# A change to a kernel

A Trainium2 kernel in raw Bass. Each change is traced through the code before it is run; then its result is given, and at the end why.

## The inputs

From the reference program:

~~~python
D_MODEL = 1024
BATCH = 1
SEQ = 1024
DEPTH = 1
DEC_BATCH = 8
DEC_SEQ = 1
PAST_LEN = 512
PAGE_SIZE = 128
D_MIX = D_MODEL
D_GROUP = D_MIX // 4
HEAD_DIM = D_GROUP // 4
H_FOX = D_GROUP // HEAD_DIM
H_NSA = D_GROUP // HEAD_DIM
G_NSA = 2
H_MEM = D_GROUP // HEAD_DIM
D_FOX = H_FOX * HEAD_DIM
D_NSA = H_NSA * HEAD_DIM
D_POOL = D_GROUP
D_MEMX = H_MEM * HEAD_DIM
KV_NSA = G_NSA * HEAD_DIM
POOL_WINDOWS = (2, 4, 8, 16)
N_POOL_GROUPS = len(POOL_WINDOWS)
POOL_GW = D_POOL // N_POOL_GROUPS
POOL_BUF = max(POOL_WINDOWS) - 1
N_MEM = 256
NSA_BLOCK = 64
NSA_TOPN = 16
NSA_WINDOW = 512
NSA_CMP_HID = 256
Q_BLOCK = 128
FGT_BIAS_MEAN = 3.0
RMS_EPS = 1e-6
NEG_INF = -1e30
FORCE_SCORE = 1e4
D_IN = 3 * D_FOX + H_FOX + D_NSA + 6 * KV_NSA + 3 * H_NSA + D_POOL + D_MEMX + D_MIX
kernel_name = "hymba_fox_nsa_pool_decoder_step"
F32 = jnp.float32
_drawn_inputs = setup_inputs
def setup_inputs(seed: int = 0) -> dict:
    key = jax.random.key(seed)
    k = jax.random.split(key, 24)
    n_pages = PAST_LEN // PAGE_SIZE
    n_used = DEC_BATCH * n_pages
    n_phys = n_used + max(1, n_used // 4)
    w_buf = min(NSA_WINDOW, PAST_LEN)
    def nrm(kk, shape, s=1.0):
        return s * jax.random.normal(kk, shape, F32)
    return {
        "x_prompt": nrm(k[0], (BATCH, SEQ, D_MODEL)),
        "x_sample": nrm(k[1], (DEC_BATCH, DEC_SEQ, D_MODEL)),
        "cache_fox_kv": nrm(k[2], (DEPTH, n_phys, PAGE_SIZE, 2, H_FOX, HEAD_DIM)),
        "cache_fox_lf": jax.nn.log_sigmoid(FGT_BIAS_MEAN + nrm(k[3], (DEPTH, n_phys, PAGE_SIZE, H_FOX))),
        "cache_nsa_kv": nrm(k[4], (DEPTH, n_phys, PAGE_SIZE, 4, G_NSA, HEAD_DIM)),
        "state_nsa_win": nrm(k[5], (DEPTH, DEC_BATCH, w_buf, 2, G_NSA, HEAD_DIM)),
        "state_pool": nrm(k[6], (DEPTH, DEC_BATCH, POOL_BUF, D_POOL)),
        "cache_mem_kv": nrm(k[7], (DEPTH, DEC_BATCH, N_MEM, 2, H_MEM, HEAD_DIM)),
        "page_table": jax.random.permutation(k[8], n_phys)[:n_used].reshape(DEC_BATCH, n_pages).astype(jnp.int32),
        "mem_prompt": nrm(k[9], (BATCH, N_MEM, D_MODEL)),
        "norm_g": 1.0 + nrm(k[10], (DEPTH, D_MODEL), 0.05),
        "w_in": nrm(k[11], (DEPTH, D_MODEL, D_IN), D_MODEL ** -0.5),
        "b_fgt": FGT_BIAS_MEAN + nrm(k[12], (DEPTH, H_FOX), 0.5),
        "nsa_pe": nrm(k[13], (DEPTH, 2, NSA_BLOCK, HEAD_DIM), 0.1),
        "nsa_w1": nrm(k[14], (DEPTH, 2, NSA_BLOCK * HEAD_DIM, NSA_CMP_HID), (NSA_BLOCK * HEAD_DIM) ** -0.5),
        "nsa_w2": nrm(k[15], (DEPTH, 2, NSA_CMP_HID, HEAD_DIM), (NSA_CMP_HID / 2.0) ** -0.5),
        "pool_w": nrm(k[16], (DEPTH, N_POOL_GROUPS, POOL_GW, POOL_GW), POOL_GW ** -0.5),
        "pool_scale": 1.0 + nrm(k[17], (DEPTH, D_POOL), 0.1),
        "w_mem_kv": nrm(k[18], (DEPTH, D_MODEL, 2 * D_MEMX), D_MODEL ** -0.5),
        "w_out": nrm(k[19], (DEPTH, D_MIX, D_MODEL), D_MIX ** -0.5),
        "final_g": 1.0 + nrm(k[20], (D_MODEL,), 0.05),
    }
def setup_inputs(seed=0):
    import zlib
    import numpy as np
    out = dict(_drawn_inputs(seed))
    spreads = {}
    factors = {'cache_fox_lf': 4.847, 'nsa_pe': 4.883}
    for name, (base, spread) in spreads.items():
        noise = np.random.default_rng([zlib.crc32(name.encode()), seed]).standard_normal(out[name].shape)
        drawn = base * np.exp(spread * noise) if base else spread * noise
        out[name] = jnp.asarray(drawn.astype(out[name].dtype))
    for name, factor in factors.items():
        out[name] = (out[name] * factor).astype(out[name].dtype)
    return out
~~~

## The kernel

This version passes the check below. Parts that the changes do not touch are left out, as marked.

~~~python
from contextlib import ExitStack
import concourse.bass as bass
from concourse import mybir
F32 = mybir.dt.float32
F32R = mybir.dt.float32r
BF16 = mybir.dt.bfloat16
I32 = mybir.dt.int32
ALU = mybir.AluOpType
ACT = mybir.ActivationFunctionType
AX = mybir.AxisListType
P = 128
D = 1024
KC = D // P
# ... lines 14 to 32 left out
R_PROMPT = 2 * NCB
R_ALL = R_PROMPT + 2 * NB * SCB
NJ = BLK // 2
C_FOXQ, C_FOXK, C_FOXV, C_F = 0, 256, 512, 768
C_NSAQ, C_NSAKV, C_G, C_POOL, C_MEMQ, C_Z = 772, 1028, 1796, 1808, 2064, 2320
TILES = [("memq", 0, C_MEMQ), ("memq", 1, C_MEMQ + 128),
         ("foxk", 0, C_FOXK), ("memk", 0, 0), ("memv", 0, 256), ("foxk", 1, C_FOXK + 128),
         ("memk", 1, 128), ("memv", 1, 384), ("gate", 0, C_F),
         ("foxv", 0, C_FOXV), ("foxv", 1, C_FOXV + 128), ("foxq", 0, C_FOXQ), ("foxq", 1, C_FOXQ + 128),
         ("kc", 0, C_NSAKV), ("nsaq", 0, C_NSAQ), ("vc", 0, C_NSAKV + 128), ("nsaq", 1, C_NSAQ + 128),
         ("ks", 0, C_NSAKV + 256), ("vs", 0, C_NSAKV + 384), ("vw", 0, C_NSAKV + 640), ("kw", 0, C_NSAKV + 512),
         ("pool", 0, C_POOL), ("pool", 1, C_POOL + 128)]
TILES += [("z", j, C_Z + 128 * (0, 1, 6, 7, 2, 3, 4, 5)[j]) for j in range(8)]
NT = len(TILES)
AT = {(w, j): m for m, (w, j, _) in enumerate(TILES)}
DVE_TAKES = [sum(1 for w, _, _ in TILES[:m] if w not in ("z", "gate")) for m in range(NT + 1)]
VSI = {("foxv", 0): 0, ("foxv", 1): 1, ("kc", 0): 2, ("vc", 0): 3, ("vs", 0): 4, ("vw", 0): 5,
       ("pool", 0): 6, ("pool", 1): 7}
KNI = {"foxk": 0, "ks": 4, "kw": 6}
QNI = {"foxq": 0, "nsaq": 4, "memq": 8}
def attention_units():
    mem = [("mem", j, i2, 0, 4) for i2 in range(NQ // 2) for j in range(2)]
    fox = [("fox", j, i, 0, i + 1) for i in (3, 7, 6, 5, 4, 2, 1, 0) for j in range(2)]
    nsa = [("sel", j, i, 0, i + 1) for i in range(NQ) for j in range(2)]
    nsa += [("win", j, i, max(0, i - WIN_T), min(i, WIN_T) + 1) for i in range(NQ) for j in range(2)]
    return mem, fox, sorted(nsa, key=lambda u: (u[4] != 4, -u[4]))
MEM_U, FOX_U, NSA_U = attention_units()
UNITS = MEM_U + FOX_U + NSA_U
WIN_U = next(u for u in range(len(UNITS)) if UNITS[u][0] == "win" and UNITS[u][2] >= WIN_T)
NSA_0 = len(MEM_U) + len(FOX_U)
FOX_0 = len(MEM_U)
G0 = [0]
for _u in UNITS:
    G0.append(G0[-1] + max(2, (2 * _u[4] + 3) // 4))
def groups(u):
    n, blocks = G0[u + 1] - G0[u], 2 * UNITS[u][4]
    cuts = [(blocks * k + n - 1) // n for k in range(n + 1)]
    return [(G0[u] + k, cuts[k], cuts[k + 1] - cuts[k]) for k in range(n)]
def phase_of(u):
    return next((a, b) for a, b in PHASE if a <= u < b)
def turn_bank(u, g):
    return 4 + (g - G0[u] + (u == NSA_0)) % 3
def value_bank(u):
    two = range(u, min(u + 2, phase_of(u)[1]))
    return 7 if any(UNITS[w][4] > 4 for w in two) else 6 + (u - phase_of(u)[0]) % 2
def bank_used(u, bank):
    return max((w + 1 for w in range(phase_of(u)[0], u) if value_bank(w) == bank), default=0)
def key_parts(nk):
    return [(0, 3, 1), (3, 2, 1)] if nk == 5 else [(c, min(4, nk - c), 0) for c in range(0, nk, 4)]
STEPS = [("item", 0), ("item", 1), ("item", 2), ("item", 3), ("part", 0), ("item", 4), ("item", 5), ("part", 1),
         ("item", 6), ("part", 2), ("item", 7), ("part", 3), ("item", 8), ("part", 4), ("item", 9), ("take", 0),
         ("part", 5), ("item", 10), ("take", 1), ("project", 2), ("pe", 0), ("pair", 0), ("pair", 1), ("take", 2),
         ("project", 3), ("pair", 2), ("pair", 3), ("take", 3), ("project", 4), ("natural", 3), ("take", 4),
# ... lines 86 to 96 stand in the diff
         ("project", 17), ("pair", 12), ("pair", 13), ("pair", 14), ("pair", 15), ("take", 17),
         ("project", 18), ("natural", 17), ("compressed", 0), ("take", 18),
         ("compress", 1), ("cmp_scores", 0), ("natural", 18), ("compressed", 1),
# ... lines 100 to 106 stand in the diff
         ("project", 25), ("take", 25), ("pool_map", 1), ("sample_keys", 0), ("sample_values", 0), ("mix", 0)]
SPARE = {("forget", 0): (None, 3), ("forget", 1): (None, 4), ("natural", 18): (0, 1), ("compressed", 1): (None, 2), ("natural", 19): (3, 4)}
O_AT = {"fox": 0, "mem": 2, "sel": 4, "win": 4, "pool": 6}
CHUNK = [0, 1, 6, 7, 2, 3, 4, 5]
Q_AT = {"mem": 2, "fox": 0, "sel": 0, "win": 0}
K_AT = {"mem": 6, "fox": 4, "sel": 4, "win": 6}
PHASE = [(0, len(MEM_U)), (len(MEM_U), len(MEM_U) + len(FOX_U)), (len(MEM_U) + len(FOX_U), len(UNITS))]
ZK = AT["z", 3]
KEY_SLOT = {(i, c): 2 * i + c for i in range(4) for c in range(2)}
def score_bank(u, e):
    if u in (PHASE[0][0], PHASE[1][0], PHASE[2][0]):
# ... lines 118 to 124 stand in the diff
    return (g + 1) // 2
def odd(g):
    return g // 2
def build(nc, x_p, x_s, c_fox, c_lf, c_nsa, st_win, st_pool, c_mem, ptab, mem_p, norm_g, w_in, b_f, pe_, w1,
          w2, pool_w, pool_s, w_mem, w_out, fin_g,
          y_p, y_s, o_foxkv, o_lf, o_nsakv, o_nsawin, o_pool, o_memkv, o_foxkv_s, o_lf_s, o_nsakv_s, o_win_s,
          o_pool_s):
    with ExitStack() as ctx:
        def sb(name, shape, dt=F32):
            return ctx.enter_context(nc.sbuf_tensor(name, shape, dt))
        def twin(name, shape):
            with nc.sbuf_tensor(name, shape, F32R) as same_bytes:
                return same_bytes
        def sem(name):
            return ctx.enter_context(nc.semaphore(name))
        ctx.enter_context(nc.allow_non_contiguous_dma(reason="small strided rows"))
        forget_rows = nc.dram_tensor("forget_rows", [H, T], F32, kind="Internal")
        HH = sb("HH", [P, KC * TT], F32R)
        HL = sb("HL", [P, KC * TT], F32R)
        WR = sb("WR", [P, 2, KC, P])
        WH = sb("WH", [P, 2, KC, P], F32R)
        WL = sb("WL", [P, 2, KC, P], F32R)
        AUGR = twin("AUGR", [P, 8, TT])
        AUG = sb("AUG", [P, 8, TT])
        XTR = twin("XTR", [P, TT])
        XT = sb("XT", [P, TT])
        NAT = sb("NAT", [P, NQ * 512])
        VW = sb("VW", [P, NQ * P])
        KWR = twin("KWR", [P, 4 * P])
        KW = sb("KW", [P, 4 * P])
        with nc.sbuf_tensor("MR", [P, 2, KC, NMEM], F32R) as mem_rows:
            mth, mtl = mem_rows[:, 0, :, :], mem_rows[:, 1, :, :]
        PPR = twin("PR", [P, 4 * 1024])
        PP = sb("PP", [P, 4 * 1024])
        OBR = twin("OBR", [P, 4096 + NJ * (R_ALL + 1)])
        OB = sb("OB", [P, 4096 + NJ * (R_ALL + 1)])
        ident = sb("ident", [P, P])
        identr = sb("identr", [P, P], F32R)
        identb = sb("identb", [P, P], BF16)
        m_diag = sb("m_diag", [P, P], BF16)
        m_win = sb("m_win", [P, P], BF16)
        m_cmp = sb("m_cmp", [P, NQ, NCB], BF16)
        FORGET = [AUG[:, 6, 0:T], AUG[:, 7, 0:T], VW[:, :], XT[:, 0:T]]
        RAMP = OB[:, 8192:8192 + T]
        RAMPW = NAT[:, :].rearrange("p (t c) -> p t c", t=NQ)[:, 0:WIN_T + 1, 0:P]
        seen0 = sb("seen0", [P, NCB])
        lf = sb("lf", [P, NQ + 1, H])
        fga = sb("fga", [P, NQ + 1, 16])
        bfb = sb("bfb", [P, H])
        stat = sb("stat", [P, 64])
        rms = sb("rms", [P, 32])
        epsc = sb("epsc", [P, 1])
# ... lines 177 to 202 left out
        gg = NAT[:, 3072:3072 + KC * NB].rearrange("p (k b) -> p k b", k=KC)
        def gated(t):
            return gg if t == NQ else oT[:, :, t * P:(t + 1) * P]
        def part_of(x_, t):
            return x_[:, (1 - t % 2) * 1024:(2 - t % 2) * 1024].rearrange("p (k c) -> p k c", k=KC)[:, :, 0:P if t < NQ else NB]
        def products(t):
            return 8 if t < 2 else 9 if t < 5 else 10
        def sums_at(u):
            if UNITS[u][0] == "mem":
                return KW[:, u % 2 * 256:(u % 2 + 1) * 256], VW[:, 0:256]
            if UNITS[u][0] == "fox":
                return KW[:, u % 2 * P:(u % 2 + 1) * P], KW[:, 256:256 + P]
            return XT[:, u % 2 * P:(u % 2 + 1) * P], XT[:, 512:512 + P]
        def sums_twin(u):
            if UNITS[u][0] == "mem":
                return KWR[:, u % 2 * 256:(u % 2 + 1) * 256]
            return (KWR if UNITS[u][0] == "fox" else XTR)[:, u % 2 * P:(u % 2 + 1) * P]
# ... lines 220 to 226 left out
        def turned_p(u, f, n):
            c = (0 if UNITS[u][0] == "mem" else 2 * TT) + f * P
# ... lines 229 to 238 left out
        hh = HH[:, 0:KC * TT].rearrange("p (k t) -> p k t", k=KC)
        hl = HL[:, 0:KC * TT].rearrange("p (k t) -> p k t", k=KC)
# ... lines 241 to 244 left out
        oT = OB[:, 0:8192].rearrange("p (c t) -> p c t", c=KC)
# ... lines 246 to 261 left out
        PS = ctx.enter_context(nc.psum_tensor("PS", [P, 8, 512], F32))
# ... lines 263 to 277 left out
        def nat_place(what, j):
            return {"memk": (nat, P * j), "memv": (nat, 256 + P * j), "foxk": (nat, P * j),
                    "foxv": (nat, 256 + P * j), "kc": (nat, 0), "vc": (nat, P), "ks": (nat, 256),
# ... lines 281 to 286 left out
        def xt_free(eng, m, copied):
            if m in (AT["foxv", 0], AT["foxv", 1]):
                a, d = mark["natural", AT["foxv", 0]] if m == AT["foxv", 1] else mark["gates", 0]
# ... lines 290 to 307 left out
        s_wo = [sem(f"s_wo{i}") for i in range(KC)]
# ... lines 309 to 316 left out
        s_S = sem("s_S")
        s_nm = sem("s_nm")
        s_P = sem("s_P")
        s_pT = sem("s_pT")
# ... lines 321 to 326 left out
        s_on = sem("s_on")
# ... lines 328 to 415 left out
        def wo_raw(j):
            if j < 2:
                return WR[:, (NT + j) % 2, :, :]
            if j < 4:
                return PP[:, (j % 2) * 1024:(j % 2 + 1) * 1024].rearrange("p (k c) -> p k c", k=KC)
            return AUG[:, j - 1, 0:1024].rearrange("p (k c) -> p k c", k=KC)
# ... lines 422 to 424 left out
        def _(pe):
# ... lines 426 to 435 left out
                nD[0] += 1
                return bk(7)
            def spare_job(side, bank):
                (nD if side else nA)[0] += 1
                return bk(bank)
            def jobs_taken():
                pe.wait_ge(s_fA, nA[0])
                pe.wait_ge(s_fD, nD[0])
            def item(i):
                rows = NB if i == 8 else P
                if i < 9:
                    pe.wait_ge(s_xn, i + 1)
                    src = OBR[0:rows, 4096 + i % 2 * 1024:4096 + (i % 2 + 1) * 1024]
                else:
                    pe.wait_ge(s_x[i % 4], 16 * (i // 4 + 1))
                    src = OBR[:, i % 4 * 1024:(i % 4 + 1) * 1024]
                for half in range(2):
                    if i:
                        pe.wait_ge(s_lo, 2 * i - 1 + half)
                    for k in range(4):
                        last = tr(bk(6 + half)[:, k * P:k * P + rows].bitcast(F32R),
                                  src[:, (4 * half + k) * P:(4 * half + k + 1) * P], identr[0:rows, 0:rows])
                    last.then_inc(s_itT, 1)
            def passes(out, lhs, rhs, k):
                mm(out, lhs[0], rhs[0], start=(k == 0), stop=False)
                mm(out, lhs[0], rhs[1], start=False, stop=False)
                return mm(out, lhs[1], rhs[0], start=False, stop=(k == KC - 1))
            def project(m):
                what = TILES[m][0]
                s = m % 2
                pe.wait_ge(s_split, m + 1)
                if m >= 2:
                    pe.wait_ge(s_eva, m - 1)
                    pe.wait_ge(s_evd, DVE_TAKES[m - 1])
                if what in ("memk", "memv"):
                    for k in range(KC):
                        last = passes(bk(3 * s)[:, 0:NMEM], (WH[:, s, k, :], WL[:, s, k, :]),
                                      (mth[:, k, :], mtl[:, k, :]), k)
                elif what == "gate":
                    pe.wait_ge(s_gw, 1)
                    for c in range(3):
                        t = slice(c * CH, (c + 1) * CH)
                        out = bk(3 * s + c)
                        for k in range(KC):
                            if k < KC - 1:
                                mm(out[0:48, 0:CH], WH[:, s, k, 0:48], hh[:, k, t], start=(k == 0), stop=False)
                            mm(out[0:16, 0:CH], WH[:, s, k, 0:16], hl[:, k, t], start=False, stop=False)
                        last = mm(out[0:48, 0:CH], WH[:, s, KC - 1, 0:48], hh[:, KC - 1, t], start=False, stop=True)
                else:
                    for c in range(3):
                        for k in range(KC):
                            t = slice(c * CH, (c + 1) * CH)
# ... lines 488 to 500 stand in the diff
            def project_part(m, c):
                if c == 0:
                    pe.wait_ge(s_split, m + 1)
                pe.wait_ge(s_lo, (6, 12, 18)[c])
                t = slice(c * CH, (c + 1) * CH)
                for k in range(KC):
                    last = passes(bk(3 * m + c)[:, 0:CH], (WH[:, m, k, :], WL[:, m, k, :]), (hh[:, k, t], hl[:, k, t]), k)
                if c == 2:
                    last.then_inc(s_proj, 1)
            def project_chunk(m, c):
                s = m % 2
                if c == 0:
                    pe.wait_ge(s_split, m + 1)
                    taken(m - 1)
                t = slice(c * CH, (c + 1) * CH)
                for k in range(KC):
                    last = passes(bk(1 + c)[:, 0:CH], (WH[:, s, k, :], WL[:, s, k, :]), (hh[:, k, t], hl[:, k, t]), k)
                last.then_inc(s_proj if c == 2 else s_zp, 1)
            def taken(m):
                pe.wait_ge(s_eva, m + 1)
                pe.wait_ge(s_evd, DVE_TAKES[m + 1])
            def natural(m):
                what = TILES[m][0]
                taken(m)
                spare = SPARE.get(("natural", m))
                halves = {"memk": ((0,), (1,)), "memv": ((0,), (1,)), "kw": ((4, 5), (6, 7))}.get(
                    what, (range(4), range(4, 8)))
                for side, tiles in enumerate(halves):
                    out = spare_job(side, spare[side]) if spare else job_a() if side == 0 else job_d()
                    for n, t in enumerate(tiles):
                        if what == "memk":
                            last = tr(out[:, n * P:(n + 1) * P].bitcast(F32R), AUGR[:, 6 + TILES[m][1], t * P:(t + 1) * P],
                                      identr[:, :])
                        elif what == "foxk":
                            last = tr(out[:, n * P:(n + 1) * P].bitcast(F32R), AUGR[:, 4 + TILES[m][1], t * P:(t + 1) * P],
                                      identr[:, :])
                        elif what in ("ks", "kw"):
                            slot = {"ks": 4, "kw": 6}[what]
                            for a in range(2):
                                last = tr(out[:, n * P + a * DH:n * P + a * DH + DH].bitcast(F32R),
                                          AUGR[0:DH, slot + a, t * P:(t + 1) * P], identr[0:DH, 0:DH])
                        else:
                            last = tr(out[:, n * P:(n + 1) * P].bitcast(F32R), XTR[:, t * P:(t + 1) * P], identr[:, :])
                    last.then_inc(s_TA if side == 0 else s_TD, 1)
            def scores(u):
                what, j, i, k0, nk = UNITS[u]
                done = u - 2 if nk <= 4 and u and UNITS[u - 1][4] <= 4 else u - 1
                if done >= 0 and UNITS[done][0] == "mem":
                    pe.wait_ge(s_P, 2 * (done + 1))
                elif done >= 0:
                    pe.wait_ge(s_nm, 2 * (done + 1))
                q, k = AUG[:, Q_AT[what] + j, :], AUG[:, K_AT[what] + j, :]
# ... lines 553 to 557 left out
                                      q[r, (2 * i + a) * P:(2 * i + a + 1) * P], k[r, 0:NMEM], start=True, stop=True)
                    last.then_inc(s_S, 1)
                    return
                masks = {nk - 1: m_diag} if what == "fox" and i == 3 else {}
                parts = [(c, n, skip, e) for c, n, skip in key_parts(nk) for e in range(2)]
                inside = {c: [b for b in masks if c <= b < c + n] for c, n, _, _ in parts}
                for c, n, skip, e in parts:
                    r, at = slice(e * DH, (e + 1) * DH), (skip + c) % 4 * P
                    last = mm(bk(score_bank(u, e) + (skip + c) // 4)[:, at:at + n * P], q[r, i * P:(i + 1) * P],
                              k[r, (k0 + c) * P:(k0 + c + n) * P], start=True, stop=not inside[c])
                for c, n, skip, e in parts:
                    for b in inside[c]:
                        at = (skip + b) % 4 * P
                        last = mm(bk(score_bank(u, e) + (skip + b) // 4)[:, at:at + P], identb[:, :],
                                  masks[b][:, :], start=False, stop=(b == inside[c][-1]))
                last.then_inc(s_S, 1)
            def turn_p(u):
                nk = UNITS[u][4]
                for g, f0, n in groups(u):
                    if g - G0[u] == 3:
                        pe.wait_ge(s_cA if g % 2 else s_cD, even(g - 2) if g % 2 else odd(g - 2))
                    if bank_used(u, turn_bank(u, g)):
                        pe.wait_ge(s_on, bank_used(u, turn_bank(u, g)))
                    for f in range(f0, f0 + n):
                        if f % nk == 0:
                            pe.wait_ge(s_P, 2 * (u + 1) if u < phase_of(u)[0] + 2 else 2 * u + 1 + f // nk)
                        p0 = prob_slot(u) + f // nk * 1024 + f % nk * P
                        last = tr(bk(turn_bank(u, g))[:, (f - f0) * P:(f - f0 + 1) * P].bitcast(F32R), PPR[:, p0:p0 + P],
                                  identr[:, :])
                    last.then_inc(s_pT, 1)
            def weigh_v(u):
                what, j, i, k0, nk = UNITS[u]
                pe.wait_ge(s_cA, even(G0[u + 1]))
                pe.wait_ge(s_cD, odd(G0[u + 1]))
                if bank_used(u, value_bank(u)):
                    pe.wait_ge(s_on, bank_used(u, value_bank(u)))
                wide = 2 if what == "mem" else 1
                bank = value_bank(u)
                for b in range(2 if what == "mem" else nk):
                    for e in range(2):
                        h, t = 2 * j + e, k0 + b
                        v = {"fox": nat[:, t, 256 + h * DH:256 + (h + 1) * DH],
                             "mem": nat[:, t, 256 + h * DH:256 + (h + 1) * DH],
                             "sel": nat[:, t, 384 + j * DH:384 + (j + 1) * DH],
                             "win": vw[:, t, j * DH:(j + 1) * DH]}[what]
                        if what == "mem":
                            p_ = turned_p(u, 4 * e, 4).rearrange("p (a t c) -> p t a c", a=2, t=2)[:, b]
                        else:
                            p_ = turned_p(u, nk * e + b, 1)
                        mm(bk(bank)[e * DH:(e + 1) * DH, 0:wide * P], v, p_, start=(b == 0),
                           stop=(b == (1 if what == "mem" else nk - 1)))
                pe.wait_ge(s_rb, u + 1)
# ... lines 610 to 616 stand in the diff
                    taken(8)
                elif u0 == FOX_0:
                    taken(12)
                scores(u0 + 1)
                if u0 == NSA_0:
                    taken(20)
# ... lines 623 to 632 stand in the diff
                out = job_a() if n % 2 == 0 else job_d()
                pe.wait_ge(s_pair[n], 64 * (kind + 1))
                for a in range(2):
                    q = 16 * kind + 2 * n + a
                    for g in range(2):
                        for r in range(2):
                            last = mm(out[r * DH:(r + 1) * DH, (2 * g + a) * P:(2 * g + a + 1) * P],
                                      pair_slot(q)[:, r, g * DH:(g + 1) * DH], ident[:, :], start=True, stop=True)
                last.then_inc(s_TA if n % 2 == 0 else s_TD, 1)
                mark["pair", kind, n] = (s_TA, nA[0]) if n % 2 == 0 else (s_TD, nD[0])
            def pe_turn():
                pe.wait_ge(s_cst, 96)
                out = job_d()
                for kind in range(2):
                    last = tr(out[:, kind * NJ:(kind + 1) * NJ], pes[:, kind, :], ident[64:96, 64:96])
                last.then_inc(s_TD, 1)
            def compress(kind):
                a, d = mark["pair", 7 if kind == 0 else 15]
                pe.wait_ge(s_fA, a)
                pe.wait_ge(s_fD, d)
                pe.wait_ge(s_fta, kind + 1)
                pe.wait_ge(s_ftd, kind + 1)
                for c in range(8):
                    n = 8 * kind + c
                    pe.wait_ge(s_w1[n % 4], 16 * (n // 4 + 1))
                    for jj in range(4):
                        j = 4 * c + jj
                        for e in range(2):
                            last = mm(bk(3 * kind + e)[:, 0:R_ALL + 1], w1s[:, n % 4, jj, e * P:(e + 1) * P], FT[:, j, :],
                                      start=(j == 0), stop=(j == NJ - 1))
                    last.then_inc(s_w1u, 1)
            def compress_out(kind):
                pe.wait_ge(s_hs, kind + 1)
                if kind == 0:
                    out = job_a()
                    for a in range(2):
                        mm(out[0:DH, 0:R_PROMPT], W2[:, 0, a, :], HS[:, a, 0:R_PROMPT], start=(a == 0), stop=(a == 1))
                    for g in range(2):
                        c0 = R_PROMPT + g * NB * SCB
                        for a in range(2):
                            last = mm(out[g * DH:(g + 1) * DH, 64:64 + NB * SCB], W2[:, 0, a, :],
                                      HS[:, a, c0:c0 + NB * SCB], start=(a == 0), stop=(a == 1))
                    last.then_inc(s_TA, 1)
                else:
                    out = spare_job(1, SPARE["compressed", 1][1])
                    for h in range(H):
                        g = h // 2
                        for a in range(2):
                            mm(out[32 * h:32 * h + NCB, h * DH:(h + 1) * DH], HS[:, a, g * NCB:(g + 1) * NCB],
                               W2[:, 1, a, :], start=(a == 0), stop=(a == 1))
                    for g in range(2):
                        c0 = R_PROMPT + g * NB * SCB
# ... lines 685 to 688 left out
            def gates():
# ... lines 690 to 870 left out
            def mix():
                taken(NT - 1)
                for t in range(NQ + 1):
                    if t == 1:
                        values(0)
                    if 1 <= t < NB:
                        values(t)
                    if t == NB - 1:
                        values_new()
                    pe.wait_ge(s_gl, t + 1)
                    if t >= 2:
                        pe.wait_ge(s_y1, t - 1)
                    s = t % 2
                    if t == NQ:
                        for half in range(2):
                            for k in range(KC):
                                c = slice(half * 512, (half + 1) * 512)
                                both = TH[:, 1024 + k * P:1024 + k * P + 32 + NB]
                                rest = both[:, 0:NB], wol[:, CHUNK[k], c]
                                if k == KC - 1:
                                    mm(bk(half)[0:NB, :], *rest, start=False, stop=False)
                                last = mm(bk(half)[0:32 + NB, :], both, woh[:, CHUNK[k], c], start=(k == 0),
                                          stop=(k == KC - 1))
                                if k < KC - 1:
                                    mm(bk(half)[0:NB, :], *rest, start=False, stop=False)
                        last.then_inc(s_y, 1)
                        continue
                    for half in range(2):
                        if t == 0:
                            pe.wait_ge(s_wol, KC // 2 * (half + 1))
                        if t == NB - 1 and half == 1:
                            values_turn()
                        for k in range(KC):
                            g = part_of(TH, t)[:, k, :], part_of(TL, t)[:, k, :]
                            c = slice(half * 512, (half + 1) * 512)
                            last = passes(bk(2 * s + half), g, (woh[:, CHUNK[k], c], wol[:, CHUNK[k], c]), k)
                    last.then_inc(s_y, 1)
            for step, n in STEPS:
                if step == "item":
                    if n == 0:
                        pe.wait_ge(s_pc, 1)
                    item(n)
                elif step == "project":
                    if n == 3:
                        pe.wait_ge(s_lo, 22)
                    if n in (16, 19):
                        pe.wait_ge(s_hs, 1 if n == 16 else 2)
                    project(n)
                elif step == "chunk":
                    if n == 33:
                        pe.wait_ge(s_fD, mark["forget", 1][1])
                    if n == 60:
                        pe.wait_ge(s_fA, mark["natural", 18][0])
# ... lines 924 to 929 stand in the diff
                elif step == "pe":
                    pe.wait_ge(s_lo, 22)
                    pe_turn()
# ... lines 933 to 939 stand in the diff
                        pe.wait_ge(s_fA, mark["natural", 19][0])
# ... lines 941 to 946 stand in the diff
                elif step == "compress":
                    taken(14 if n == 0 else 17)
                    compress(n)
                elif step == "compressed":
                    compress_out(n)
                elif step == "cmp_scores":
                    cmp_scores()
                elif step == "cmp_turn":
                    cmp_turn()
                elif step == "cmp_out":
                    cmp_out(n)
                elif step == "pool_last":
                    pool_last()
                elif step == "pool_map":
                    pool_map(n)
                elif step == "sample_new":
                    sample_new()
                elif step == "sample_keys":
                    sample_keys()
                elif step == "sample_values":
                    sample_values()
                elif step == "mix":
                    mix()
                if step not in ("project", "chunk", "part", "gather", "take", "pool_mean"):
                    mark[step, n] = (nA[0], nD[0])
        @block.scalar
        def _(act):
            act1 = nc.scalar.activation
            nA, own = [0], [0]
            def link(ins):
                own[0] += 1
                ins.then_inc(s_a, 1)
                act.wait_ge(s_a, own[0])
            def job(bank=6):
                nA[0] += 1
                act.wait_ge(s_TA, nA[0])
                return bk(bank)
            def done(ins):
                ins.then_inc(s_fA, 1)
            def copy(out, in_, scale=None):
                if scale is None:
                    return act1(out, in_, ACT.Copy)
                return act1(out, in_, ACT.Copy, scale=scale)
            def square(i):
                rows = NB if i == 8 else P
                act.wait_ge(s_x[i % 4], 16 * (i // 4 + 1))
                if i == 0:
                    act.wait_ge(s_pc, 1)
                act1(NAT[0:rows, 3072:4096], xr[0:rows, i % 4, :], ACT.Square,
                     accum_out=rms[0:rows, i:i + 1]).then_inc(s_sq, 1)
                act.wait_ge(s_sq, i + 1)
                act1(rms[0:rows, 16 + i:17 + i], rms[0:rows, i:i + 1], ACT.Sqrt, bias=epsc[0:rows, :],
# ... lines 999 to 1005 left out
            def take(m):
# ... lines 1007 to 1012 left out
                if what == "gate":
                    act.wait_ge(s_TD, mark["natural", 7][1])
# ... lines 1015 to 1019 left out
                elif what == "memv":
                    if j:
                        act.wait_ge(s_TA, mark["natural", AT["memv", 0]][0])
                        act.wait_ge(s_TD, mark["natural", AT["memv", 0]][1])
# ... lines 1024 to 1028 left out
                elif what in KNI:
                    slot = {"foxk": 4 + j, "ks": 4, "kw": 6}[what]
# ... lines 1031 to 1059 left out
            def natural(m):
                what, j, _ = TILES[m]
                out = job(SPARE.get(("natural", m), (6, 7))[0])
# ... lines 1063 to 1066 left out
            def exps(u, heads=(0, 1)):
                for e in heads:
                    act.wait_ge(s_nm, 2 * u + e + 1)
                    if u >= 2 and UNITS[u][0] == "mem":
                        act.wait_ge(s_pT, G0[u - 1])
                    c, nk = prob_slot(u) + e * 1024, UNITS[u][4]
                    if UNITS[u][0] == "mem":
# ... lines 1074 to 1083 left out
            def take_sums(u):
                w = 2 * P if UNITS[u][0] == "mem" else P
                act.wait_ge(s_pv, u + 1)
                if u:
                    act.wait_ge(s_on, u)
                copy(sums_at(u)[1][:, 0:w], bk(value_bank(u))[:, 2 * P:2 * P + w]).then_inc(s_rt, 1)
            def attend(u0, u1):
                for u in range(u0, u1 + 2):
                    wide = u < u1 and (UNITS[u][4] > 4 or u == u0 + 1)
                    split = u0 < u < u1 and not wide and UNITS[u][0] == "mem"
                    if u0 < u < u1 and not wide:
                        exps(u, (0,) if split else (0, 1))
                    late = u0 <= u - 1 < u1 and G0[u - 1] % 2 == 0
                    if u - 2 >= u0 and not late:
                        take_sums(u - 2)
                    if u0 <= u - 1 < u1:
                        for g, f, n in groups(u - 1):
                            if g % 2 == 0:
                                act.wait_ge(s_pT, g + 1)
                                if u - 2 >= u0:
                                    act.wait_ge(s_pv, u - 1)
                                copy(turned_p(u - 1, f, n), bk(turn_bank(u - 1, g))[:, 0:n * P]).then_inc(s_cA, 1)
                                if u - 2 >= u0 and late and g == G0[u - 1]:
                                    take_sums(u - 2)
                    if u0 < u < u1 and (wide or split):
                        exps(u, (1,) if split else (0, 1))
# ... lines 1110 to 1119 left out
            for step, n in STEPS:
# ... lines 1121 to 1127 left out
                elif step == "take":
                    take(n)
                elif step == "natural":
                    natural(n)
                elif step == "pair" and n % 2 == 0:
# ... lines 1133 to 1136 left out
                elif step == "first":
                    exps(PHASE[n][0])
                elif step == "attend":
                    attend(*PHASE[n])
                elif step == "gates":
# ... lines 1142 to 1146 left out
                elif step == "gather":
# ... lines 1148 to 1237 left out
        def _(dve):
# ... lines 1239 to 1269 left out
            def take(m):
# ... lines 1271 to 1280 left out
                elif what == "memv":
                    if j:
                        dve.wait_ge(s_TA, mark["natural", AT["memv", 0]][0])
                        dve.wait_ge(s_TD, mark["natural", AT["memv", 0]][1])
# ... lines 1285 to 1289 left out
                elif what in KNI:
                    slot = {"foxk": 4 + j, "ks": 5, "kw": 7}[what]
# ... lines 1292 to 1306 left out
            def natural(m):
                what, j, _ = TILES[m]
                out = job(SPARE.get(("natural", m), (6, 7))[1])
# ... lines 1310 to 1313 left out
            def negmax(u):
                what, j, i, k0, nk = UNITS[u]
# ... lines 1316 to 1318 left out
                for e in range(2):
# ... lines 1320 to 1333 left out
                    if what == "win" and k0 + WIN_T == UNITS[u][2]:
# ... lines 1335 to 1338 left out
            def spread_sums(u):
                what, j, i, _, _ = UNITS[u]
# ... lines 1341 to 1344 left out
                if 2 <= u < NSA_0:
                    dve.wait_ge(s_pv, u - 1)
                if u >= NSA_0:
# ... lines 1348 to 1357 left out
            def norm(u):
                what, j, i, _, _ = UNITS[u]
# ... lines 1360 to 1362 left out
                if what in ("mem", "fox"):
                    v.tensor_tensor(dst, bk(value_bank(u))[:, 0:w], sums_at(u)[1], ALU.mult).then_inc(s_on, 1)
                    return
                if u - 3 >= NSA_0:
                    dve.wait_ge(s_oa, u - 2 - NSA_0)
                v.tensor_tensor(gated_part(u), bk(value_bank(u))[:, 0:P], sums_at(u)[1], ALU.mult).then_inc(s_on, 1)
            def attend(u0, u1):
                for u in range(u0, u1 + 2):
                    if u == WIN_U:
                        dve.wait_ge(s_nst, 64)
                        link(v.tensor_copy(RAMPW, RAMP[:, T - (WIN_T + 1) * P:T].rearrange("p (t c) -> p t c", c=P)))
                        link(v.tensor_tensor(RAMPW[:, 0, :], RAMPW[:, 0, :], m_win[:, :], ALU.add))
                    if u0 + 1 < u < u1:
                        negmax(u)
                    if u0 <= u - 1 < u1:
                        wide = UNITS[u - 1][4] > 4
                        if not wide:
                            spread_sums(u - 1)
                        for g, f, n in groups(u - 1):
                            if g % 2:
                                dve.wait_ge(s_pT, g + 1)
                                if u - 2 >= u0:
                                    dve.wait_ge(s_pv, u - 1)
                                v.tensor_copy(turned_p(u - 1, f, n), bk(turn_bank(u - 1, g))[:, 0:n * P]).then_inc(s_cD, 1)
                    if u == u0 + 1:
                        negmax(u)
                    if u - 2 >= u0:
                        norm(u - 2)
                    if u0 <= u - 1 < u1 and wide:
                        spread_sums(u - 1)
            def pool_mean(j):
# ... lines 1394 to 1441 left out
            def gate_lo(t):
# ... lines 1443 to 1445 left out
                low = part_of(TL, t) if t < NQ else TH[:, 1024:2048].rearrange("p (k c) -> p k c", k=KC)[:, :, 32:32 + NB]
# ... lines 1447 to 1451 left out
            for step, n in STEPS:
# ... lines 1453 to 1463 left out
                elif step == "take":
                    take(n)
# ... lines 1466 to 1469 left out
                elif step == "natural":
                    natural(n)
                elif step == "pair" and n % 2 == 1:
# ... lines 1473 to 1476 left out
                elif step == "first":
                    if n == 1:
                        dve.wait_ge(s_aug, 64)
                    negmax(PHASE[n][0])
                elif step == "attend":
                    attend(*PHASE[n])
                elif step == "gates":
# ... lines 1484 to 1517 left out
                elif step == "gather":
# ... lines 1519 to 1570 left out
                elif step == "pool_mean":
# ... lines 1572 to 1577 left out
                    pool_mean(n)
# ... lines 1579 to 1752 left out
        def _(pool):
# ... lines 1754 to 1765 left out
            ones = onesc[:, 0:1].unsqueeze(2).to_broadcast([P, KC, P])
# ... lines 1767 to 1826 left out
            for u in range(FOX_0 + 2, NSA_0):
                _, j, i, _, _ = UNITS[u]
# ... lines 1829 to 1842 left out
            def gate_spread(u):
                what, j, i, _, _ = UNITS[u]
                at, k = H + 6 * j + (1 if what == "sel" else 2), 32 + 4 * (u % 4)
                pool.wait_ge(s_rc, u - NSA_0 + 1)
                if u - 2 >= NSA_0:
# ... lines 1848 to 1851 left out
            def add_part(u):
                what, j, i, _, _ = UNITS[u]
                dst = oT[:, O_AT[what] + j, i * P:(i + 1) * P]
                pool.wait_ge(s_on, u + 1)
                if u > NSA_0:
                    pool.wait_ge(s_oa, u - NSA_0)
                g.tensor_tensor(dst, dst, gated_part(u), ALU.add).then_inc(s_oa, 1)
            pool.wait_ge(s_gate, 1)
            for u in range(NSA_0, len(UNITS) + 1):
                if u < len(UNITS):
                    gate_spread(u)
                if u > NSA_0:
# ... lines 1864 to 1871 left out
        def _(sp):
# ... lines 1873 to 1893 left out
            def load_pair(q):
# ... lines 1895 to 1897 left out
                if q == 12:
                    sp.wait_ge(s_on, PHASE[0][1])
                if q == 20:
                    sp.wait_ge(s_nst, 32)
                if q >= 28:
                    sem_, val = mark["pair", 1, (q - 28) // 2]
# ... lines 1904 to 1939 left out
            jobs_done("natural", 7)
# ... lines 1941 to 1951 left out
            for h in range(H):
                if h == 3:
                    jobs_done("natural", AT["foxv", 1])
# ... lines 1955 to 1959 left out
            sp.wait_ge(s_on, PHASE[1][1])
# ... lines 1961 to 1964 left out
            jobs_done("natural", AT["foxk", 1])
# ... lines 1966 to 1983 left out
            jobs_done("natural", 18)
            store_nat(o_nsakv[0, 0].rearrange("(t p) a g d -> p t (a g d)", p=P), nat)
            jobs_done("natural", 19)
# ... lines 1987 to 1998 left out
            jobs_done("natural", 20)
            store_nat(ow[:, :, 0, :], kw)
            sp.wait_ge(s_on, len(UNITS))
# ... lines 2002 to 2145 left out
    for i, shape in enumerate(_OUTS):
# ... lines 2147 to 2150 left out
~~~

## The check

Each version is built for the chip and then run in the instruction-level simulator with its race detector on. The run must end, and the outputs must be finite and agree with the reference within bounds. A version can fail by a data race, a semaphore race, a deadlock, NaN or inf, wrong values, a read of memory that it has not written, or a refusal by the build. The simulator fills memory that was never written with NaN and refuses most reads of bytes that still belong to an earlier tile.

## Change 1, to the kernel above

~~~diff
--- before.py
+++ after.py
@@ -86,11 +86,11 @@
          ("project", 5), ("natural", 4), ("take", 5), ("project", 6), ("pair", 4), ("pair", 5), ("take", 6),
          ("project", 7), ("natural", 6), ("take", 7), ("first", 0), ("natural", 7), ("project", 8), ("take", 8),
          ("attend", 0),
-         ("chunk", 27), ("gates", 0), ("pair", 6), ("chunk", 28), ("chunk", 29), ("take", 9),
+         ("chunk", 28), ("gates", 0), ("pair", 6), ("chunk", 29), ("take", 9),
          ("chunk", 30), ("natural", 9), ("forget", 0), ("forget", 1), ("chunk", 31), ("chunk", 32), ("take", 10),
          ("chunk", 33), ("natural", 10), ("chunk", 34), ("chunk", 35), ("take", 11),
          ("chunk", 36), ("first", 1), ("pair", 7), ("chunk", 37), ("chunk", 38), ("take", 12), ("attend", 1),
-         ("project", 13), ("natural", 2), ("natural", 5), ("take", 13), ("gather", 0),
+         ("chunk", 40), ("chunk", 41), ("natural", 2), ("natural", 5), ("take", 13), ("gather", 0),
          ("project", 14), ("natural", 13), ("take", 14),
          ("project", 15), ("take", 15), ("compress", 0), ("pair", 8), ("pair", 9), ("gather", 1),
          ("project", 16), ("pair", 10), ("pair", 11), ("natural", 15), ("take", 16),
@@ -100,7 +100,7 @@
          ("project", 19), ("cmp_turn", 0), ("take", 19),
          ("chunk", 60), ("natural", 19), ("cmp_out", 0), ("chunk", 61), ("first", 2), ("cmp_out", 1), ("chunk", 62),
          ("take", 20), ("attend", 2),
-         ("project", 21), ("natural", 20), ("take", 21), ("pool_mean", 0),
+         ("chunk", 64), ("chunk", 65), ("natural", 20), ("take", 21), ("pool_mean", 0),
          ("project", 22), ("take", 22), ("pool_mean", 1),
          ("project", 23), ("pool_last", 0), ("pool_map", 0), ("take", 23),
          ("project", 24), ("take", 24), ("sample_new", 0),
@@ -118,7 +118,7 @@
         return 4 + e
     if u == PHASE[2][0] + 1:
         return 3 + e
-    return 2 * e + (u % 2 if UNITS[u][4] <= 4 else 0)
+    return 2 * e + ((u + 1) % 2 if UNITS[u][4] <= 4 else 0)
 def prob_slot(u):
     return u % 2 * 2048
 def even(g):
@@ -488,13 +488,13 @@
                             last = passes(bk(3 * s + c)[:, 0:CH], (WH[:, s, k, :], WL[:, s, k, :]),
                                           (hh[:, k, t], hl[:, k, t]), k)
                 last.then_inc(s_proj, 1)
-            def chunk(m, c):
+            def chunk(m, c, ks=range(KC)):
                 s = m % 2
-                if c == 0:
+                if c == 0 and ks[0] == 0:
                     pe.wait_ge(s_split, m + 1)
                     taken(m - 2)
                 t = slice(c * CH, (c + 1) * CH)
-                for k in range(KC):
+                for k in ks:
                     last = passes(bk(3 * s + c)[:, 0:CH], (WH[:, s, k, :], WL[:, s, k, :]), (hh[:, k, t], hl[:, k, t]), k)
                 if c == 2:
                     last.then_inc(s_proj, 1)
@@ -610,7 +610,7 @@
                 for a in range(wide):
                     last = tr(bk(bank)[:, (2 + a) * P:(3 + a) * P].bitcast(F32R), sums_twin(u)[:, a * P:(a + 1) * P], identr[:, :])
                 last.then_inc(s_pv, 1)
-            def attend(u0, u1):
+            def attend(u0, u1, beside):
                 jobs_taken()
                 turn_p(u0)
                 if u0 == 0:
@@ -623,10 +623,12 @@
                 for u in range(u0 + 2, u1 + 2):
                     if u < u1:
                         scores(u)
+                    else:
+                        chunk(beside, 0, range(0, 3) if u == u1 else range(3, 6))
                     weigh_v(u - 2)
                     if u - 1 < u1:
                         turn_p(u - 1)
-                pe.wait_ge(s_on, u1)
+                chunk(beside, 0, range(6, KC))
                 pe.wait_ge(s_cA, even(G0[u1]))
                 pe.wait_ge(s_cD, odd(G0[u1]))
             def pair_job(n, kind):
@@ -924,6 +926,8 @@
                         pe.wait_ge(s_fD, mark["compressed", 1][1])
                     chunk(n // 3, n % 3)
                 elif step == "natural":
+                    if n in (2, 20):
+                        pe.wait_ge(s_on, PHASE[1 if n == 2 else 2][1])
                     natural(n)
                 elif step == "part":
                     project_part(n % 2, n // 2)
@@ -933,7 +937,7 @@
                 elif step == "pair":
                     pair_job(n % 8, n // 8)
                 elif step == "attend":
-                    attend(*PHASE[n])
+                    attend(*PHASE[n], (9, 13, 21)[n])
                 elif step == "first":
                     taken((6, 11, 19)[n])
                     if n == 2:
@@ -941,6 +945,7 @@
                         pe.wait_ge(s_fD, mark["natural", 19][1])
                     scores(PHASE[n][0])
                 elif step == "gates":
+                    pe.wait_ge(s_on, PHASE[0][1])
                     gates()
                 elif step == "forget":
                     forget_t(n)
~~~

### Trace

1. The hunks in order.
 - STEPS, first hunk: chunk 27 goes, chunk 28 moves ahead of gates, and ("project", 13) becomes chunks 40 and 41.
 - STEPS, second hunk: ("project", 21) becomes chunks 64 and 65.
 - `score_bank`: the parity of the ordinary units turns from `u % 2` to `(u + 1) % 2`, which touches PSUM banks 0 to 3.
 - `chunk`: takes a range `ks`, and its opening waits run only when `ks[0] == 0`.
 - PE `attend`: takes `beside` and issues that tile's chunk 0 in three pieces during the last two trips. The closing `pe.wait_ge(s_on, u1)` goes.
 - `natural` 2 and 20 and `gates` gain a wait on `s_on`; the `attend` step passes 9, 13 or 21.

2. Unit numbers. With T = 1024, NQ is 8. MEM_U has 8 units (0–7), FOX_U 16 (8–23) and NSA_U 32 (24–55), so PHASE is (0,8), (8,24), (24,56). The sort key `(u[4] != 4, -u[4])` puts the nk = 4 NSA units first: sel i=3 for both j, then win i=3 for both j, where `min(i, WIN_T) + 1` is 4 with a 512 window. Units 24 to 27 therefore all have nk = 4, and nk = 8 follows at 28.

3. Chunk arithmetic. 28 and 29 are (9,1) and (9,2); 40 and 41 are (13,1) and (13,2); 64 and 65 are (21,1) and (21,2). With chunk 0 inside `attend`, each tile gets its three column blocks once, and `s_proj` rises once, at c == 2. The pieces are k 0–2, 3–5 and 6–7. In `passes`, `start=(k == 0)` falls only in the first piece and `stop` only in the last, so the accumulation group stays one group. Tiles 9, 13 and 21 all have s = 1, so chunk 0 lies in bank 3.

4. Is bank 3 free when the first piece is issued, at u == u1? The last two units of each phase are u1−2 (even) and u1−1 (odd), with nk at most 4. Under the new parity, u1−2 lies in banks 1 and 3 and u1−1 in banks 0 and 2. On trip u1−1, `turn_p(u1-2)` waits `s_P` at `2 * u + 1 + f // nk`, which ends at 2(u1−1), so both heads of unit u1−2 have been exponentiated. `exps` itself waits `s_nm`, so negmax is past too. Bank 3 has been read out by then, in all three phases. That is the purpose of the parity turn.

5. Do other matmuls run between the pieces in bank 3? `weigh_v` writes banks 6 and 7, since nk is at most 4 at each phase's end. `turn_p(u1-1)` has two groups, in banks 4 and 5. The PSUM page of the Trainium skill says a `first_mm` clears bits over its own 2 KiB bank only, so bank 3's partial sum survives.

6. The removed `s_on` wait. After `attend`, chunks (m,1) and (m,2) write banks 4 and 5. Those banks were last read by the turned copies, which the remaining `s_cA` and `s_cD` waits cover. The first steps after each `attend` to touch bank 6 or 7 are gates, natural 2 and natural 20, and each now waits `s_on` at 8, 24 or 56. Closed by these added waits.

7. Could the chunk's opening waits hang? `taken(m - 2)` asks for takes 7, 11 and 19, which STEPS places before the respective `attend`. `s_split` at 10, 14 and 22 is raised in lines left out, so whether a split could sit behind the end of the phase cannot be settled here.

8. The parity turn at the starts of the phases, phase 0. Unit 0 is in banks 4 and 5. Unit 1 moves to 0 and 2, and `taken(8)` precedes `scores(u0 + 1)`, freeing tile 8's banks 0–2. Unit 2 moves to 1 and 3 and shares nothing with unit 1. Its wait on unit 0 (done = u − 2) suffices.

9. Phase 1. Unit 8 is in 4 and 5; unit 9 in 0 and 2 after `taken(12)`. Unit 10 has nk = 8 and uses 0–3, with done = 9. Unit 18 follows nk = 5, so done = 17, banks 1 and 3. Units 19 to 23 alternate 0/2 and 1/3 with done two back. No overlap without a wait.

10. Phase 2. Unit 24 returns `4 + e`: banks 4 and 5. Unit 25 returns `3 + e`, a line the change leaves alone: banks 3 (e = 0) and 4 (e = 1). Unit 26 returns `2 * e + ((26 + 1) % 2)`: banks 1 and 3. Under the old parity it was 0 and 2, disjoint from unit 25. Is anything holding `scores(26)` until unit 25 has left bank 3?

11. The waits in `scores(26)`: nk = 4 and `UNITS[25][4]` = 4, so `done = u - 2 if nk <= 4 ...` gives 24. That unit is "sel", so the PE executes `pe.wait_ge(s_nm, 2 * (done + 1))`, that is 50. `exps` uses `2 * u + e + 1`, so two increments belong to each unit; 50 means unit 24 is finished, and unit 25 raises it to 51 and 52. Nothing of unit 25 is awaited.

12. The PE neighbours. The stream is `turn_p(24)`, `scores(25)`, `taken(20)`, then trip u = 26 begins with `scores(26)`. `taken(20)` counts evacuations of take 20, which stands before ("attend", 2) in STEPS, so it orders nothing about unit 25. The waits that would reach unit 25, in `weigh_v(24)` and `turn_p(25)`, come after `scores(26)` in the same trip.

13. The DVE side. In its `attend`, trip u = 25 copies the odd group of unit 24 and only then, at `if u == u0 + 1`, calls `negmax(25)`, which must consume unit 25's scores from banks 3 and 4. Its body is left out, but `scores` uses `s_nm` as its release of score banks for non-mem units, and `exps` for unit 25 also comes after it. So DVE's read of bank 3 (unit 25, e = 0) and the PE's e = 1 matmul of unit 26 into bank 3, columns 0:512, are unordered. The PE may well run first, since it needs only the `s_nm` of the earlier unit 24. The PSUM page says engines must be guarded per bank × quadrant and that the hardware does not arbitrate; here the same columns are overwritten as well.

14. Does unit 27 repeat it? It uses banks 0 and 2, with done = 25, so it does not conflict. Unit 28 has nk = 8 and done = 27. The overlap is only 25 against 26.

15. Weighing. The moved chunks, accumulation group and `s_on` waits hold as far as printed. The parity turn did not carry over to the special `3 + e` placement of unit 25, so `scores(26)` writes bank 3 with no wait on unit 25's reader. Missing order is there on every schedule, and the race detector should report it. Wrong values would follow only if the detector were silent. A hang from an unseen split remains a small possibility. The forecast is a data race on PSUM bank 3.

Verdict before the run: it fails with a data race (chance of passing: 5 in 100).

### Result

The version failed with a data race.

~~~text
PsumBankConflict: PSUM bank conflict (core 0): PE WRITE(PS) and the earlier DVE READ(PS) both use PSUM bank 3, partitions 0-31, and nothing orders them: the earlier instruction is DVE instruction #338 and engine PE is only synchronized with DVE instructions through #335.
Prior Instruction I-7213 : DVE TENSOR_TENSOR_REDUCE_ADD_MIN wait:S[s_pT]>=60 out=[dt.float32@PP_set+2048:[[4096, 128], [1, 512]], dt.float32@stat_set+4:[[64, 128], [1, 1]]] in=[dt.float32@PS_set+1536:[[4096, 128], [1, 512]], dt.float32@OB_set+8704:[[9248, 128], [1, 512]], 300000000000000000000000000000000000000, -0.015625] isa_opcode=174 verify=True op_name=TENSOR_TENSOR_REDUCE_ADD_MIN rd1_en=True subdim=0 shape=CustomDveShape.TTSS imm2=0.0 row=1 perf_max=0 stateful=False 
Current Instruction I-2821 :  PE Matmult out=[dt.float32@PS_set+1536:[[4096, 128], [1, 512]]] in=[dt.float32@AUG_set+534576:[[8256, 64], [1, 512]], dt.float32@AUG_set+528768:[[8256, 64], [1, 128]]] start_tensor_calc=True stop_tensor_calc=True tile_size=(64, 128) tile_position=(64, 0)  update:S[s_S]++1
~~~

## Trying a fix

Steps 10 to 13 found this: DVE instruction #338, with input at PS_set+1536, is likely `negmax(25)` reading head 0 in bank 3, and I-2821 is `scores(26)`, e = 1. The PE's knowledge through #335 stops short of #338, as it must with `s_nm` only at 50. `scores(26)` has to wait for 52.

~~~diff
--- before.py
+++ after.py
@@ -545,5 +545,5 @@
             def scores(u):
                 what, j, i, k0, nk = UNITS[u]
-                done = u - 2 if nk <= 4 and u and UNITS[u - 1][4] <= 4 else u - 1
+                done = u - 2 if nk <= 4 and u and UNITS[u - 1][4] <= 4 and u != NSA_0 + 2 else u - 1
                 if done >= 0 and UNITS[done][0] == "mem":
                     pe.wait_ge(s_P, 2 * (done + 1))
~~~

`scores(26)` now waits for `s_nm` at 52, so both heads of unit 25 have been read. `scores(25)` is already issued, and the printed DVE order reaches `negmax(25)` without unit 26, so a hang is unlikely. Units 1, 2, 9 and 10 need no such wait. The first two phases ran past their early chunks; a late split for tile 21, or a fault near the end of phase 2, could still have been hidden. Chance of passing: 87 in 100.

The patched version passed the check.

The run confirms that waiting for `s_nm` 52 cures the race; the patched version was not run on a chip. It gives up issuing `scores(26)` ahead of unit 25's row reductions; head 0's count, 51, would cover bank 3. The placement `3 + e` is another place where a mend could be tried; none was run. "Units 1, 2, 9 and 10 need no such wait" holds for unit 10 only in that nothing had to be added: it uses banks 0 to 3, must wait for unit 9, and already does. That nothing hangs rested partly on the left-out `spread_sums` body.

## Why change 1 failed

A wait on the unit two back is enough only if neighbouring units use disjoint score banks or another wait covers the shared bank. Units 24 and 25 share bank 4, and there `turn_p(24)` waits for `s_P` at 50 before `scores(25)`. Units 25 and 26 were disjoint before the change: unit 25 in banks 3 and 4, unit 26 in 0 and 2. After it unit 26 is in 1 and 3, and no wait covers bank 3. The PSUM page says colliding engines in one bank and quadrant are not arbitrated. On a chip the scores could be overwritten or misread, so harm is real, though not run.

The trace in hindsight. The forecast was right. Steps 10, 11 and 13 decided it.

Step 12 is false in part: "The waits that would reach unit 25, in `weigh_v(24)`". Those waits name `G0[25]` and `s_rb` 25, which are unit 24's counts; only `turn_p(25)`, which waits `s_P` at 52, reaches unit 25. The finding is unaffected.

Step 1 is also false in part: "in three pieces during the last two trips". Only two pieces fall in those trips; `chunk(beside, 0, range(6, KC))` stands after the loop. Nothing in the forecast rests on it.

Step 13 rested on a left-out `negmax` body; the printed DVE read supports it. Step 7 left the splits open; the patched version keeps the same chunks and runs to the end, so there is no hang in that run.

To carry over. When the rule that chooses banks changes, recompute the banks of every unit with a special-case placement against its neighbours, using the release wait that each neighbour really executes.
